# A change to a kernel

A Trainium2 kernel in Tile. Each change is traced through the code before it is run; then its result is given, and at the end why.

## The inputs

From the reference program:

~~~python
D_MODEL = 2048
BATCH = 1
SEQ = 256
DEPTH = 1
CTX_LEN = 256
GRID_W = 64
MIX_W = 2 * D_MODEL
SSD_W = MIX_W // 2
SSD_HEADS = 32
SSD_HEAD_DIM = SSD_W // SSD_HEADS
SSD_GROUPS = 8
SSD_STATE = 128
SSD_CHUNK = 128
CONV_W = 5
MLP_W = MIX_W - SSD_W
MLP_GROUPS = 16
MLP_GROUP_DIM = MLP_W // MLP_GROUPS
MLP_CHUNK = 128
GN = SSD_GROUPS * SSD_STATE
XBC_W = SSD_W + 2 * GN
DT_W = 2 * SSD_HEADS
IN_W = XBC_W + DT_W + SSD_W + 3 * MLP_W
EPS = 1e-6
kernel_name = "hybrid_ssd_chunkmlp_prefix_dit"
_drawn_inputs = setup_inputs
def setup_inputs(seed: int = 0) -> dict:
    key = jax.random.key(seed)
    ks = jax.random.split(key, 20)
    D = D_MODEL
    nrm = jax.random.normal
    x = nrm(ks[0], (BATCH, SEQ, D), jnp.float32)
    c = nrm(ks[1], (BATCH, D), jnp.float32)
    ctx = nrm(ks[2], (BATCH, CTX_LEN, D), jnp.float32)
    c_ctx = nrm(ks[3], (D,), jnp.float32)
    w_ada = nrm(ks[4], (DEPTH, D, 3 * D), jnp.float32) * (0.5 * D ** -0.5)
    b_ada = 0.01 * nrm(ks[5], (DEPTH, 3 * D), jnp.float32)
    g_pre = 1.0 + 0.05 * nrm(ks[6], (DEPTH, D), jnp.float32)
    g_post = 1.0 + 0.05 * nrm(ks[7], (DEPTH, D), jnp.float32)
    w_in = nrm(ks[8], (DEPTH, D, IN_W), jnp.float32) * D ** -0.5
    conv_w = nrm(ks[9], (DEPTH, CONV_W, XBC_W), jnp.float32) * CONV_W ** -0.5
    conv_b = 0.01 * nrm(ks[10], (DEPTH, XBC_W), jnp.float32)
    u_dt = jax.random.uniform(ks[11], (DEPTH, 2, SSD_HEADS), jnp.float32)
    dt0 = jnp.exp(u_dt * (np.log(0.1) - np.log(0.001)) + np.log(0.001))
    dt_bias = dt0 + jnp.log(-jnp.expm1(-dt0))
    a_log = jnp.log(jax.random.uniform(ks[12], (DEPTH, 2, SSD_HEADS), jnp.float32, 1.0, 16.0))
    d_skip = 1.0 + 0.1 * nrm(ks[13], (DEPTH, SSD_HEADS), jnp.float32)
    g_ssd = 1.0 + 0.05 * nrm(ks[14], (DEPTH, SSD_W), jnp.float32)
    g_v = 1.0 + 0.05 * nrm(ks[15], (DEPTH, MLP_W), jnp.float32)
    w_s = nrm(ks[16], (DEPTH, MLP_GROUPS, MLP_CHUNK, MLP_CHUNK), jnp.float32) * (0.5 * MLP_CHUNK ** -0.5)
    b_s = 1.0 + 0.05 * nrm(ks[17], (DEPTH, MLP_GROUPS, MLP_CHUNK), jnp.float32)
    g_mlp = 1.0 + 0.05 * nrm(ks[18], (DEPTH, MLP_W), jnp.float32)
    w_out = nrm(ks[19], (DEPTH, MIX_W, D), jnp.float32) * MIX_W ** -0.5
    return {"x": x, "c": c, "ctx": ctx, "c_ctx": c_ctx, "w_ada": w_ada, "b_ada": b_ada,
            "g_pre": g_pre, "g_post": g_post, "w_in": w_in, "conv_w": conv_w, "conv_b": conv_b,
            "dt_bias": dt_bias, "a_log": a_log, "d_skip": d_skip, "g_ssd": g_ssd, "g_v": g_v,
            "w_s": w_s, "b_s": b_s, "g_mlp": g_mlp, "w_out": w_out}
def setup_inputs(seed=0):
    import zlib
    import numpy as np
    out = dict(_drawn_inputs(seed))
    spreads = {}
    factors = {'ctx': 5.583,
     'c_ctx': 5.269,
     'b_ada': 4.933,
     'g_post': 3.74,
     'conv_b': 8.0,
     'd_skip': 5.914,
     'g_ssd': 5.385,
     'g_v': 8.0,
     'b_s': 6.198,
     'g_mlp': 5.461}
    for name, (base, spread) in spreads.items():
        noise = np.random.default_rng([zlib.crc32(name.encode()), seed]).standard_normal(out[name].shape)
        drawn = base * np.exp(spread * noise) if base else spread * noise
        out[name] = __import__('jax').numpy.asarray(drawn.astype(out[name].dtype))
    for name, factor in factors.items():
        out[name] = (out[name] * factor).astype(out[name].dtype)
    return out
~~~

## The kernel

This version passes the check below. Parts that the changes do not touch are left out, as marked.

~~~python
from contextlib import ExitStack
import concourse.bass as bass
import concourse.tile as tile
from concourse import mybir
from concourse.masks import make_identity
from concourse._compat import with_exitstack
F32 = mybir.dt.float32
F32R = mybir.dt.float32r
BF16 = mybir.dt.bfloat16
AF = mybir.ActivationFunctionType
ALU = mybir.AluOpType
PSUM = bass.MemoryType.PSUM
P = 128
D = 2048
KT = D // P
TOK = 512
EPS = 1e-6
NGRP = 8
# ... lines 19 to 21 left out
WST = 64 + NST * P
LAST = (-1, 4, 5, 0, 1, 2, 3, 6)
WSSD = (0, 1, 2, 3, 4, 12, 5, 6, 13, 7, 8, 14, 9, 10, 15, 11)
C_BADA, C_GPRE, C_GSSD, C_GMLP, C_BS, C_CW, C_CB, NPC = 0, 48, 64, 80, 96, 112, 272, 304
def _tile_order():
    order = []
    for g in range(NGRP):
# ... lines 29 to 50 left out
):
    nc = tc.nc
    ORDER = _tile_order()
    def mkpool(**kw):
        return tc.tile_pool(reuse_waits="tile", **kw)
    cpool = ctx.enter_context(mkpool(name="cpool", bufs=1))
    hpool = ctx.enter_context(mkpool(name="hpool", bufs=1))
    wp = {}
    def load_raw(src, name):
        raw = wp["raw"].tile([P, 2048], F32, tag="raw", name=name)
        nc.sync.dma_start(raw, src)
        return raw
    def split(raw, n, name):
        hi = wp["spl"].tile([P, n], F32R, tag="hi", name=f"hi_{name}")
        lo = wp["spl"].tile([P, n], F32R, tag="lo", name=f"lo_{name}")
        nc.scalar.copy(hi, raw)
        nc.vector.tensor_tensor(lo, raw, hi.bitcast(F32), op=ALU.subtract)
        return hi, lo
    ypad = ctx.enter_context(mkpool(name="ypad", bufs=1, side="right"))
    ypad.tile([P, 120], F32, name="ypad")
    ypool = ctx.enter_context(mkpool(name="ypool", bufs=1, side="right"))
    y = ypool.tile([P, 2, D], F32, tag="big16", name="y")
    st = ExitStack()
    stx = st.enter_context(mkpool(name="stx", bufs=1, side="right"))
    wp["spl"] = st.enter_context(mkpool(name="spl0", bufs=3, side="right"))
    st2 = st.enter_context(mkpool(name="st2", bufs=2, side="right"))
    st3 = st.enter_context(mkpool(name="st3", bufs=3, side="right"))
    stp = st.enter_context(mkpool(name="stp", bufs=1, side="right"))
    wp["raw"] = st.enter_context(mkpool(name="raw0", bufs=6, side="right"))
    pc = cpool.tile([P, NPC], F32, name="pc")
    nc.scalar.dma_start(pc, pcols)
    dtc = stp.tile([P, 64], F32, name="dtc")
    ident = cpool.tile([P, P], F32, name="ident")
    make_identity(nc, ident)
# ... lines 85 to 94 left out
    tri_le = tri(cpool, "tri_le", 1, False)
    tri_ge = tri(cpool, "tri_ge", -1, False)
    tri_lt = tri(cpool, "tri_lt", 1, True)
    tri_gt = tri(cpool, "tri_gt", -1, True)
    dsk = cpool.tile([P, 32], F32, name="dsk")
# ... lines 100 to 102 left out
    nc.vector.scalar_tensor_tensor(bsc1, pc[:, C_BADA + 16 : C_BADA + 32], 1.0, pc[:, C_GPRE : C_GPRE + 16],
                                   op0=ALU.add, op1=ALU.mult)
# ... lines 105 to 109 left out
    def mm3(ps, whi, wlo, k, start, stop, lat_only=False):
        s = slice(256, 512) if lat_only else slice(0, 512)
        nc.tensor.matmul(ps, lhsT=whi, rhs=hhi[k][:, s], start=start, stop=False)
        nc.tensor.matmul(ps, lhsT=whi, rhs=hlo[k][:, s], start=False, stop=False)
        nc.tensor.matmul(ps, lhsT=wlo, rhs=hhi[k][:, s], start=False, stop=stop)
    def bc(ap, axis, n):
        u = ap.unsqueeze(axis)
        shp = list(u.shape)
        shp[axis] = n
        return u.to_broadcast(shp)
    def yseg(j):
        return y[:, j // 4, (j % 4) * 512 : (j % 4 + 1) * 512]
    zq = (yseg(2), yseg(3), yseg(7)[:, 0:256])
    zdt = yseg(1)
    slot = (1, 2, 0, 3)
    zt, e = yseg(5)[:, 0:256], yseg(5)[:, 256:512]
    s1, pl = yseg(6)[:, 0:256], yseg(6)[:, 256:512]
    s2 = yseg(4)[:, 0:256]
    at = y[:, 0, 256:512].rearrange("p (t h) -> p t h", t=4)
    fold = yseg(7)[:, 256:320]
    A = yseg(7)[:, 320:384]
    nc.vector.tensor_reduce(fold, ident.rearrange("p (g m) -> p m g", g=2), axis=mybir.AxisListType.X, op=ALU.add)
    acp = ctx.enter_context(mkpool(name="acp", bufs=2, space=PSUM))
    sps = ctx.enter_context(mkpool(name="sps", bufs=6, space=PSUM))
    def spt(shape, name):
        return sps.tile(shape, F32, tag="s", name=name)
# ... lines 136 to 143 left out
    nc.vector.tensor_reduce(sel[:, 0], ident.rearrange("p (g m) -> p m g", g=4), axis=mybir.AxisListType.X, op=ALU.add)
    nc.vector.tensor_copy(sel[:, 1:4], bc(sel[:, 0], 1, 3))
# ... lines 146 to 151 left out
    def ada_load(*cs):
        for ci in cs:
            ada_raw[ci] = load_raw(wada[ci], f"ada_{ci}")
    ada_ps = {}
    def ada_mm(ci):
        u, n, k0, nk = ada_place(ci)
        if k0 == 0:
            ada_ps[u] = spt([P, 512], f"psada{u}")
        ps = ada_ps[u]
        raw = ada_raw.pop(ci)
        for kk in range(nk):
            k = k0 + kk
            for g in range(4):
                o = (kk * 4 + g) * n
                nc.tensor.matmul(ps[32 * g : 32 * g + 32, 0:n], lhsT=sc[:, k, :], rhs=raw[:, o : o + n],
                                 start=k == 0, stop=k == KT - 1)
    def ada_fin(u):
        ps = ada_ps.pop(u)
        n = 64 * len(UNITS[u])
        tr = st2.tile([P, 128], F32, tag="row", name=f"adat{u}")
        nc.vector.transpose(tr[:, 0:n], ps[:, 0:n])
        for q, kt in enumerate(UNITS[u]):
            nc.scalar.activation(ha[:, kt, :], tr[:, 64 * q : 64 * q + 2], AF.Identity, bias=bsc1[:, kt : kt + 1],
                                 scale=pc[:, C_GPRE + kt : C_GPRE + kt + 1])
            nc.scalar.activation(hb[:, kt, :], tr[:, 64 * q + 32 : 64 * q + 34], AF.Identity,
# ... lines 177 to 183 stand in the diff
        nc.sync.dma_start(w, wst[kt])
        wraw[kt] = w
    for t in range(4):
        nc.sync.dma_start(xT[:, 4 * t : 4 * t + 4, :].rearrange("p k t -> p (k t)"), xch[t])
    ada_load(0)
    wst_load(0)
    ada_load(1, 2, 3)
    wst_load(1)
    ada_load(4, 5)
    nc.scalar.activation(sc[:, :, 0:2], sc2, AF.Silu)
    nc.scalar.activation(sc2[:, 0, 0:1], epsc, AF.Sqrt)
    psw = spt([P, 512], "psw")
# ... lines 196 to 199 left out
    pss = spt([P, TOK], "pss")
    for k in range(KT):
        sq = yseg((1, 2, 3, 6, 0)[k % 5])
        if k % 2:
            nc.vector.tensor_tensor(sq, xT[:, k, :], xT[:, k, :], op=ALU.mult)
# ... lines 205 to 212 left out
    psb = spt([P, KT], "psb")
# ... lines 214 to 216 left out
    nc.scalar.activation(rc, psb, AF.Sqrt, bias=epsc, scale=1.0 / D)
    nc.vector.reciprocal(rc, rc)
    nc.vector.tensor_copy(ss4.rearrange("p (b i) -> p b i", i=32), bc(rc, 2, 32))
# ... lines 220 to 223 left out
    psdt = spt([P, TOK], "psdt")
    psx = []
    for i in range(6):
        psx.append(spt([P, 512], f"psx{i}") if i < 4 else acp.tile([P, 512], F32, tag="acc", name=f"psx{i}"))
    psx.append(psx[3][:, 256:512])
    psx[3] = psx[3][:, 0:256]
    def split_st(kt):
        raw = wraw[kt]
        hi = wp["spl"].tile([P, WST + 64], F32R, tag="hi", name=f"hi_st{kt}")
        lo = wp["spl"].tile([P, WST - 64], F32R, tag="lo", name=f"lo_st{kt}")
        nc.scalar.copy(hi[:, 64:], raw)
        nc.vector.tensor_tensor(hi[:, 0:64], raw[:, 0:64], hi[:, 64:P].bitcast(F32), op=ALU.subtract)
        nc.vector.tensor_tensor(lo, raw[:, 64:], hi[:, P:].bitcast(F32), op=ALU.subtract)
        return hi, lo
    def make_h(kt):
        sl = (slice(256, 512), slice(0, 256))
        for v, s in enumerate(sl):
            nc.vector.scalar_tensor_tensor(xT[:, kt, s], xT[:, kt, s], ha[:, kt, v : v + 1], rb[:, s],
                                           op0=ALU.mult, op1=ALU.mult)
        for v, s in enumerate(sl):
            nc.scalar.activation(hhi[kt][:, s], xT[:, kt, s], AF.Identity, bias=hb[:, kt, v : v + 1])
        for v, s in enumerate(sl):
            nc.vector.scalar_tensor_tensor(hlo[kt][:, s], xT[:, kt, s], hb[:, kt, v : v + 1],
                                           hhi[kt][:, s].bitcast(F32), op0=ALU.add, op1=ALU.subtract)
    def dt_tok():
        nc.scalar.copy(zdt, psdt)
        ps = spt([P, 4, 64], "pstok")
# ... lines 251 to 268 stand in the diff
        nxt = [("h", kt + 1), ("s", kt + 1)]
        if kt == 0:
            return m[:1] + [("a", 2)] + m[1:2] + [("a", 3)] + m[2:3] + [("f", 1)] + nxt + m[3:] + [("a", 4), ("a", 5)]
        if kt < 3:
            f = [("f", 2)] if kt == 1 else []
            return m[:3] + [("a", 2 * kt + 4)] + m[3:5] + [("a", 2 * kt + 5)] + f + nxt + m[5:]
        if kt == KT - 1:
            out_ = [("m", i) for i in LAST]
            out_.insert(3, ("t", 0))
            for i in range(2):
                out_.insert(out_.index(("m", 4 + i)) + 1, ("z", i))
# ... lines 280 to 284 left out
        return nxt[1:] + a + f + nxt[:1] + m
    def step(kt, what, i):
        if what == "a":
            ada_mm(i)
        elif what == "f":
            ada_fin(i)
        elif what == "h":
            make_h(i)
        elif what == "s":
            sp0[i] = split_st(i)
        elif what == "z":
# ... lines 296 to 302 stand in the diff
            nc.tensor.matmul(psdt, lhsT=whi[:, 0:P], rhs=hlo[kt], start=False, stop=kt == KT - 1)
        else:
            whi, wlo = sp0[kt]
            mm3(psx[i], whi[:, (i + 1) * P : (i + 2) * P], wlo[:, i * P : (i + 1) * P], kt,
                kt == 0 and i < 6, kt == KT - 1 and i != 3, ORDER[FIRST[i]] >= 24)
    sp0[0] = split_st(0)
    ada_fin(0)
    make_h(0)
    for kt in range(KT):
        if kt + 3 < KT:
            ada_load(2 * kt + 6, 2 * kt + 7)
        if kt + 2 < KT:
            wst_load(kt + 2)
        if kt == 5:
            nc.sync.dma_start(dtc, dtp[0:1].partition_broadcast(P))
            nc.sync.dma_start(A, dtp[1:2].partition_broadcast(P))
# ... lines 319 to 325 stand in the diff
    cvs = ExitStack()
# ... lines 327 to 332 stand in the diff
            for n, j in enumerate(WSSD) if j >= 12 for hf in range(2)}
    raws, halves = {}, {}
    pos = [0, 0]
    def load_to(n):
# ... lines 337 to 347 stand in the diff
                    nc.scalar.copy(hhi[t], rq)
                    nc.vector.tensor_tensor(hlo[t], rq, hhi[t].bitcast(F32), op=ALU.subtract)
            else:
# ... lines 351 to 357 stand in the diff
    seq = [0]
    def later(dt, fn):
        queue.append((now[0] + dt, seq[0], fn))
        seq[0] += 1
    def pump(dt=0.0, flush=False):
        now[0] += dt
        while True:
            due = [q for q in queue if flush or q[0] <= now[0]]
            if not due:
                return
            q = min(due)
# ... lines 369 to 399 stand in the diff
    arow = yseg(6)[0:32].rearrange("p (a q) -> p a q", a=4)
    acs = drp.tile([32, 4 * P], F32, name="acs")
    eu = ed.rearrange("p (u h) -> p u h", h=32)
    def wctx(t, d):
        return eu[:, 4 + t if d == 0 else t]
    def wlt(d):
# ... lines 406 to 414 stand in the diff
        a8 = at.rearrange("p t (d h) -> p (t d) h", d=2)
        terms = [
            (tri_lt, slice(0, 3), slice(3, 8, 2)),
            (tri_gt, slice(3, 6), slice(0, 5, 2)),
            (ones, slice(1, 5, 3), slice(3, 5)),
            (tri_le, slice(6, 9, 2), slice(0, 7, 6)),
            (tri_ge, slice(7, 10, 2), slice(1, 8, 6)),
            (ones, slice(10, 12), slice(0, 8, 7)),
        ]
# ... lines 424 to 429 stand in the diff
    def dt_rows():
        psa = spt([32, 4, P], "psa")
        for d in range(2):
            for c in range(2):
# ... lines 434 to 439 stand in the diff
        pst = spt([P, 4, 32], "pst")
        for a in range(4):
            nc.tensor.transpose(pst[:, a, :], arow[:, a, :], ident[0:32, 0:32])
        nc.scalar.mul(acol, pst, -1.0)
    rows_ = {}
    def row_load(g):
        if g >= NGRP:
            return
        R = cv1.tile([P, 4, 2, 2, P], F32, tag="R", name=f"R{g}")
        nc.gpsimd.dma_start(R.rearrange("p h d c q -> p (h d c q)"),
                            acs[4 * g : 4 * g + 4, :].rearrange("h x -> (h x)").unsqueeze(0).partition_broadcast(P))
        rows_[g] = R
    gs_ = {}
    def hp(ap):
        return ap.rearrange("p (h q) -> p h q", h=4)
    def ssd_x(g, xi):
        S = gs_.setdefault(g, {})
        if xi == 0:
            S["xk"] = cv2.tile([P, 4, 256], F32, tag="xk", name=f"xk{g}")
        xk = S["xk"]
        xt = done.pop(4 * g + xi)
# ... lines 461 to 467 stand in the diff
        xw = cv1.tile([P, 2, 2, 256], F32, tag="xw", name=f"xw{g}")
        for t in range(2):
            for d in range(2):
                nc.gpsimd.tensor_tensor(hp(xw[:, t, d, :]), hp(xk[:, t, :]), bc(wctx(t, d)[:, h4], 2, 64), op=ALU.mult)
        xl = cv1.tile([P, 2, 256], F32, tag="xl", name=f"xl{g}")
        for d in range(2):
            nc.gpsimd.tensor_tensor(hp(xl[:, d, :]), hp(xk[:, 2 + d, :]), bc(wlt(d)[:, h4], 2, 64), op=ALU.mult)
        S["xw"], S["xl"] = xw, xl
    def ssd_b(g):
        bt = done[4 * g + 2]
        bk = cv1.tile([P, 4, P], F32, tag="bk", name=f"bk{g}")
# ... lines 479 to 564 stand in the diff
        ps = spt([P, 2, 2, P], f"psy{g}")
        for c in range(2):
            for q in range(2):
                for hh in range(2):
# ... lines 569 to 616 stand in the diff
        for hf in range(2):
            whi, wlo = half(2 * n + hf)
            for kk in range(8):
                k = 8 * hf + kk
                w = slice(kk * P, (kk + 1) * P)
# ... lines 622 to 630 stand in the diff
        nc.vector.tensor_reduce(rr[:, i, :], ssq[:, i], axis=mybir.AxisListType.X, op=ALU.add)
        nc.vector.tensor_scalar(rr[:, i, :], rr[:, i, :], 1.0 / D, EPS, op0=ALU.mult, op1=ALU.add)
        nc.scalar.activation(rr[:, i, :], rr[:, i, :], AF.Sqrt)
        nc.vector.reciprocal(rr[:, i, :], rr[:, i, :])
    lt = ExitStack()
    gs = ExitStack()
    L_ = {}
    def open_lat():
        cvs.close()
        L_["big"] = ctx.enter_context(mkpool(name="big", bufs=2, side="right"))
        L_["lt2"] = lt.enter_context(mkpool(name="lt2", bufs=2))
        gsp = gs.enter_context(mkpool(name="gsp", bufs=1))
# ... lines 643 to 646 left out
        nc.scalar.activation(L_["cb2"], L_["cb2"], AF.Silu)
    def gate_tile(j):
        raw = load_raw(wada[2 * KT + j], f"gate{j}")
        nc.vector.scalar_tensor_tensor(L_["junk2"], raw, 1.0, L_["cb2"], op0=ALU.mult, op1=ALU.mult,
                                       accum_out=gate[:, j : j + 1])
    def gate_bcast():
        gs.close()
        gp = ctx.enter_context(mkpool(name="gp", bufs=1, side="right"))
# ... lines 655 to 657 left out
        nc.vector.tensor_tensor(gate[:, 0:16], gate[:, 0:16], pc[:, C_BADA + 32 : C_BADA + 48], op=ALU.add)
# ... lines 659 to 664 left out
        nc.scalar.copy(g1, ones[0:48])
        nc.vector.tensor_tensor(gk, ident[0:48, 0:16], ident[0:48, 32:48], op=ALU.add)
        def rows():
            ps = spt([48, P], "psgt")
            nc.tensor.matmul(ps, lhsT=gate, rhs=ident, start=True, stop=True)
            nc.scalar.copy(gh, ps)
            nc.vector.tensor_tensor(gl, ps, gh.bitcast(F32), op=ALU.subtract)
            nc.vector.tensor_copy(gh[32:48], gl[32:48].bitcast(F32))
        def expand(j):
            nc.vector.tensor_tensor(gd, bc(gh.bitcast(F32), 1, 4), bc(gk[:, 4 * j : 4 * j + 4], 2, P), op=ALU.mult)
        def spread(j):
            p = spt([P, 512], f"pg{j}")
            nc.tensor.matmul(p, lhsT=g1, rhs=gd, start=True, stop=True)
            gb = G[:, j * 512 : (j + 1) * 512]
            nc.vector.tensor_tensor(gb, p, gb, op=ALU.mult)
            if j < 3:
                expand(j + 1)
        later(2, rows)
        later(4, lambda: expand(0))
        for j in range(4):
            later(7 + 3 * j, lambda j=j: spread(j))
    def trans_split(src, j4, pair, gcol, dst_hi, dst_lo, nm):
        p = spt([P, 2, 256], f"pt{nm}{j4}{pair}")
        for jj in range(2):
            j = j4 * 4 + pair * 2 + jj
            for tk in range(2):
                nc.tensor.transpose(p[:, jj, tk * P : (tk + 1) * P], src[:, tk, j * P : (j + 1) * P], ident)
        for jj in range(2):
            j = j4 * 4 + pair * 2 + jj
            gc = pc[:, gcol + j : gcol + j + 1]
            nc.scalar.mul(dst_hi(j), p[:, jj, :], gc)
            nc.vector.scalar_tensor_tensor(dst_lo(j), p[:, jj, :], gc, dst_hi(j).bitcast(F32),
                                           op0=ALU.mult, op1=ALU.subtract)
    def lat_v(j4, pa):
        cols = slice(j4 * 512, (j4 + 1) * 512)
        for tk in range(2):
            nc.scalar.copy(L_["vt"][:, tk, cols], pa[tk])
# ... lines 702 to 705 left out
    def lat_vn(j4):
        cols = slice(j4 * 512, (j4 + 1) * 512)
# ... lines 708 to 711 left out
        for tk in range(2):
            vb = L_["vt"][:, tk, cols]
            nc.vector.scalar_tensor_tensor(vb, vb, rr[:, 0, tk : tk + 1], gvb, op0=ALU.mult, op1=ALU.mult)
        L_["ws"] = ws
    def lat_sg(j4):
        ws = L_["ws"]
        L_["sg"] = []
        for tk in range(2):
            p = spt([P, 512], f"psg{j4}{tk}")
# ... lines 721 to 724 left out
            L_["sg"].append(p)
    def lat_u(j4, pa):
        for tk in range(2):
            ub = L_["lt2"].tile([P, 512], F32, tag="uz", name=f"ub{j4}{tk}")
            nc.scalar.copy(ub, pa[tk])
            p = L_["sg"][tk]
            for gi in range(4):
                g = 4 * j4 + gi
                s = slice(gi * P, (gi + 1) * P)
                nc.vector.scalar_tensor_tensor(L_["vt"][:, tk, g * P : (g + 1) * P], p[:, s],
                                               pc[:, C_BS + g : C_BS + g + 1], ub[:, s], op0=ALU.add, op1=ALU.mult)
    def lat_z(kind, j4, pa):
        src = L_["vt"] if kind == 2 else y
        cols = slice(j4 * 512, (j4 + 1) * 512)
# ... lines 739 to 741 left out
        for tk in range(2):
            sz = L_["lt2"].tile([P, 512], F32, tag="uz", name=f"sz{kind}{j4}{tk}")
            nc.scalar.activation(sz, pa[tk], AF.Silu)
            tb = src[:, tk, cols]
            nc.vector.tensor_tensor(tb, tb, sz, op=ALU.mult)
# ... lines 747 to 757 left out
    for blk in range(16):
        kind, j4 = divmod(blk, 4)
        if blk % 2 == 0:
            pa = [acp.tile([P, 512], F32, tag="acc", name=f"pa{blk}{tk}") for tk in range(2)]
        else:
            pa = [spt([P, 512], f"pa{blk}{tk}") for tk in range(2)]
        if kind == 1:
            later(3 if j4 == 0 else 0, lambda j4=j4: lat_vn(j4))
            later(10, lambda j4=j4: lat_sg(j4))
        for u in range(8):
            whi, wlo = half(base + blk * 8 + u)
            for kk in range(2):
                k = 2 * u + kk
                w = slice(kk * 512, (kk + 1) * 512)
                for tk in range(2):
                    t = slice(256 + tk * P, 256 + (tk + 1) * P)
                    nc.tensor.matmul(pa[tk], lhsT=hhi[k][:, t], rhs=whi[:, w], start=k == 0, stop=False)
                    nc.tensor.matmul(pa[tk], lhsT=hhi[k][:, t], rhs=wlo[:, w], start=False, stop=False)
                    nc.tensor.matmul(pa[tk], lhsT=hlo[k][:, t], rhs=whi[:, w], start=False, stop=k == KT - 1)
# ... lines 777 to 782 stand in the diff
        if kind == 0:
            later(0, lambda j4=j4, pa=pa: lat_v(j4, pa))
        elif kind == 1:
            later(0, lambda j4=j4, pa=pa: lat_u(j4, pa))
        else:
            later(0, lambda kind=kind, j4=j4, pa=pa: lat_z(kind, j4, pa))
            for pair in range(2):
                later(5 + 2 * pair, lambda kind=kind, j4=j4, pair=pair: lat_t(kind, j4, pair))
        if blk == 9:
            later(3, gate_bcast)
    base += 128
    pump(flush=True)
    lt.close()
    op1 = ctx.enter_context(mkpool(name="op1", bufs=1))
    op2 = ctx.enter_context(mkpool(name="op2", bufs=2))
# ... lines 798 to 801 left out
    def oproj(hf, banks, order):
        live = {}
        for (j, tk, b) in order:
# ... lines 805 to 810 left out
            t = slice(tk * P, (tk + 1) * P)
            w = slice((b % 2) * 512, (b % 2 + 1) * 512)
# ... lines 813 to 816 left out
    def ofinish(tk, b, c0, n):
        t = slice(tk * P, (tk + 1) * P)
# ... lines 819 to 825 left out
    bk0 = [acp.tile([P, 512], F32, tag="acc", name=f"pm{i}") if i < 2 else spt([P, 512], f"pm{i}") for i in range(8)]
# ... lines 827 to 830 left out
    bk1 = [acp.tile([P, 512], F32, tag="acc", name=f"pq{i}") if i < 2 else spt([P, 512], f"pq{i}") for i in range(8)]
    oproj(1, bk1, [o for o in plain if o[0] < 12])
    parts = [(tk, b, 0, 512) for tk in range(2) for b in range(4)][:-1] + [(1, 3, 0, 256), (1, 3, 256, 256)]
    for part in parts:
# ... lines 835 to 840 left out
    def o_sum(tk, b, c0=0, n=512):
        cs = slice(b * 512 + c0, b * 512 + c0 + n)
        o = ob[:, tk, cs]
        nc.vector.scalar_tensor_tensor(o, bk1[tk * 4 + b][:, c0 : c0 + n], rr[:, 2, tk : tk + 1], o, op0=ALU.mult, op1=ALU.add)
# ... lines 845 to 847 left out
        if c0 == 0:
            ogs[tk, b] = op2.tile([P, 512], F32, tag="og", bufs=5, name=f"og{tk}{b}")
        nc.vector.tensor_tensor(ogs[tk, b][:, c0 : c0 + n], o, G[:, cs], op=ALU.mult)
    def o_rms(tk):
        r = ro[:, tk : tk + 1]
        nc.vector.tensor_reduce(r, oss[:, tk, :], axis=mybir.AxisListType.X, op=ALU.add)
        nc.scalar.activation(r, r, AF.Sqrt, bias=epso, scale=1.0 / D)
    def o_rec(tk):
        nc.vector.reciprocal(ro[:, tk : tk + 1], ro[:, tk : tk + 1])
    def o_out(tk, b):
        cs = slice(b * 512, (b + 1) * 512)
        xb = xf[tk][:, cs]
        nc.vector.scalar_tensor_tensor(xb, ogs[tk, b], ro[:, tk : tk + 1], xb, op0=ALU.mult, op1=ALU.add)
        (nc.scalar if b % 2 else nc.sync).dma_start(out[tk * P : (tk + 1) * P, cs], xb)
    man = ExitStack()
    man.enter_context(tc.manual_schedule(engines={ET.DVE}))
# ... lines 864 to 880 left out
    man.close()
_INS = ["xch", "xtok", "ccols", "crow", "wada", "pcols", "dtp", "dskip", "gpost", "gv", "wst", "wxbc", "wlat", "wsp", "wout"]
_OUTS = [((256, 2048), "float32")]
def _layout(i):
# ... lines 885 to 891 left out
    a["xch"] = xc.T.reshape(4, 4, P, TOK).transpose(0, 2, 1, 3).reshape(4, P, D)
    a["xtok"] = x.reshape(2, P, D)
    a["ccols"] = np.stack([c.reshape(KT, P).T, i["c_ctx"].reshape(KT, P).T], axis=2)
# ... lines 895 to 902 left out
    cw = i["conv_w"][0].reshape(5, 32, P)[:, order].transpose(2, 1, 0).reshape(P, 160)
    cb = i["conv_b"][0].reshape(32, P)[order].T
    a["pcols"] = np.concatenate(
        [i["b_ada"][0].reshape(48, P).T, i["g_pre"][0].reshape(KT, P).T, i["g_ssd"][0].reshape(KT, P).T,
         i["g_mlp"][0].reshape(KT, P).T, i["b_s"][0].T, cw, cb], axis=1)
# ... lines 908 to 913 left out
    xbc = wk[:, :, :4096].reshape(KT, P, 32, P)[:, :, order]
    a["wst"] = np.concatenate([wk[:, :, 4096:4160], xbc[:, :, list(FIRST)].reshape(KT, P, NST * P)], axis=2)
    a["wxbc"] = xbc[:, :, list(REST)].transpose(2, 1, 0, 3).reshape(len(REST), P, D)
    cols = {"z": 4160, "u": 6208, "v": 8256, "m": 10304}
    blocks = []
    for n in "vumz":
        w = wk[:, :, cols[n] : cols[n] + 2048].reshape(4, 4, P, 4, 512)
        blocks.append(w.transpose(3, 0, 2, 1, 4).reshape(16, P, 2048))
# ... lines 922 to 925 left out
def kernel(**inputs):
# ... lines 927 to 934 left out
    for name in _INS:
        a = _np.ascontiguousarray(laid[name])
        arrays[f"in_{name}_dram"] = a
        args.append(nc.dram_tensor(f"in_{name}_dram", a.shape, _mybir.dt.from_np(a.dtype), kind="ExternalInput").ap())
    for n, (shape, dtype) in enumerate(_OUTS):
        dt = _mybir.dt.from_np(_np.dtype(dtype))
        args.append(nc.dram_tensor(f"out_{n}_dram", shape, dt, kind="ExternalOutput").ap())
# ... lines 942 to 945 left out
~~~

## The check

Each version is built for the chip and then run in the instruction-level simulator with its race detector on. The run must end, and the outputs must be finite and agree with the reference within bounds. A version can fail by a data race, a semaphore race, a deadlock, NaN or inf, wrong values, a read of memory that it has not written, or a refusal by the build. The simulator fills memory that was never written with NaN and refuses most reads of bytes that still belong to an earlier tile. Tile gives a tile its slot at its first write; tiles of one tag take their slots in the order in which the code first writes them, while other ready work may be reordered; a deadlock over slots is found when the kernel is built.

## Change 1, to the kernel above

~~~diff
--- before.py
+++ after.py
@@ -177,7 +177,7 @@
                                  bias=pc[:, C_BADA + kt : C_BADA + kt + 1])
     ET = mybir.EngineType
     man = ExitStack()
-    man.enter_context(tc.manual_schedule(engines={ET.PE, ET.DVE, ET.Activation}))
+    man.enter_context(tc.manual_schedule(engines={ET.PE, ET.DVE, ET.Activation, ET.Pool}))
     wraw = {}
     def wst_load(kt):
         w = st3.tile([P, WST], F32, tag="wst", name=f"wst{kt}")
@@ -251,18 +251,6 @@
         for t in range(4):
             nc.tensor.matmul(ps[:, slot[t], :], lhsT=zdt[:, t * P : (t + 1) * P], rhs=fold, start=True, stop=True)
         nc.vector.tensor_tensor(zt.rearrange("p (t h) -> p t h", t=4), ps, bc(dtc, 1, 4), op=ALU.add)
-    def dt_softplus():
-        tc.keep_in_program_order(nc.scalar.activation(A, A, AF.Exp))
-        nc.vector.scalar_tensor_tensor(e, zt, -1.0, zt, op0=ALU.mult, op1=ALU.min)
-        nc.scalar.activation(e, e, AF.Exp)
-        nc.vector.tensor_scalar(s1, e, 2.0, None, op0=ALU.add)
-        nc.vector.reciprocal(s1, s1)
-        nc.vector.tensor_tensor(s1, s1, e, op=ALU.mult)
-        nc.vector.tensor_tensor(s2, s1, s1, op=ALU.mult)
-        nc.vector.tensor_scalar(pl, s2, 2.0 / 15.0, None, op0=ALU.mult)
-        for m in (13, 11, 9, 7, 5, 3):
-            nc.vector.scalar_tensor_tensor(pl, pl, 2.0 / m, s2, op0=ALU.add, op1=ALU.mult)
-        nc.vector.scalar_tensor_tensor(pl, pl, 2.0, s1, op0=ALU.add, op1=ALU.mult)
     sp0 = {}
     def row_steps(kt):
         m = [("m", i) for i in range(-1, NST)]
@@ -296,7 +284,6 @@
             nc.vector.tensor_copy(zq[i], psx[4 + i])
         elif what == "t":
             dt_tok()
-            dt_softplus()
         elif i < 0:
             whi, _ = sp0[kt]
             nc.tensor.matmul(psdt, lhsT=whi[:, 0:P], rhs=hhi[kt], start=kt == 0, stop=False)
@@ -319,7 +306,6 @@
             nc.sync.dma_start(dsk, dskip.partition_broadcast(P))
         for what, i in row_steps(kt):
             step(kt, what, i)
-    man.close()
     st.close()
     wp["raw"] = ctx.enter_context(mkpool(name="rawp", bufs=4))
     wp["spl"] = ctx.enter_context(mkpool(name="splp", bufs=4))
@@ -327,6 +313,7 @@
     drp = ctx.enter_context(mkpool(name="drp", bufs=1, space=bass.MemoryType.DRAM))
     cv1 = cvs.enter_context(mkpool(name="cv1", bufs=1))
     cv2 = cvs.enter_context(mkpool(name="cv2", bufs=2))
+    cv3 = cvs.enter_context(mkpool(name="cv3", bufs=3))
     stream = [wxbc[i] for i in range(len(REST))] + [wlat[i] for i in range(64)]
     stream += [wout[16 + j] for j in range(16)] + [wout[j] for j in WSSD]
     hold = {2 * (len(stream) - 16 + n) + hf: 4 * (j - 12) + 2 * hf
@@ -337,11 +324,23 @@
         while pos[0] < min(n, len(stream)):
             raws[pos[0]] = load_raw(stream[pos[0]], f"w{pos[0]}")
             pos[0] += 1
+    def raw_half(u):
+        load_to(u // 2 + 3)
+        return raws[u // 2][:, (u % 2) * 1024 : (u % 2 + 1) * 1024]
+    def split_hi(u):
+        raw = raw_half(u)
+        hi = wp["spl"].tile([P, 1024], F32R, tag="hi", name=f"hi_w{u}")
+        nc.scalar.copy(hi, raw)
+        halves[u] = (hi, None)
+    def split_lo(u):
+        hi = halves[u][0]
+        lo = wp["spl"].tile([P, 1024], F32R, tag="lo", name=f"lo_w{u}")
+        nc.vector.tensor_tensor(lo, raw_half(u), hi.bitcast(F32), op=ALU.subtract)
+        halves[u] = (hi, lo)
     def split_to(n):
         while pos[1] < min(n, 2 * len(stream)):
             u = pos[1]
-            load_to(u // 2 + 3)
-            raw = raws[u // 2][:, (u % 2) * 1024 : (u % 2 + 1) * 1024]
+            raw = raw_half(u)
             if u in hold:
                 for q in range(2):
                     rq, t = raw[:, q * 512 : (q + 1) * 512], hold[u] + q
@@ -351,7 +350,11 @@
                 halves[u] = split(raw, 1024, f"w{u}")
             pos[1] += 1
     def half(u):
-        split_to(u + 4)
+        if pos[1]:
+            split_to(u + 4)
+        else:
+            later(0.1, lambda: split_hi(u + 3))
+            later(1.4, lambda: split_lo(u + 3))
         return halves.pop(u)
     queue = []
     now = [0.0]
@@ -369,31 +372,40 @@
             queue.remove(q)
             q[2]()
     done = {}
-    def conv_silu(i, src):
+    def conv_tile(i, src, d0, ds):
         ch = ORDER[i]
         lat = ch >= 24
         n = 256 if lat else 512
-        acc = cv2.tile([P, n], F32, tag="acc", name=f"acc{i}")
         cw = pc[:, C_CW + 5 * i : C_CW + 5 * i + 5]
-        nc.scalar.activation(acc, src, AF.Identity, bias=pc[:, C_CB + i : C_CB + i + 1], scale=cw[:, 2:3])
         l0 = 0 if lat else 256
-        acc4 = acc[:, l0 : l0 + 256].rearrange("p (r t) -> p r t", r=4)
-        src4 = src[:, l0 : l0 + 256].rearrange("p (r t) -> p r t", r=4)
-        for k in (0, 1, 3, 4):
-            s = k - 2
-            parts = [(acc4, src4, 64)]
-            if not lat:
-                parts.append((acc[:, 0:256], src[:, 0:256], 256))
-            for (a, z, w) in parts:
-                o0, o1 = max(0, -s), w - max(0, s)
-                ao = a[..., o0:o1]
-                zi = z[..., o0 + s : o1 + s]
-                nc.vector.scalar_tensor_tensor(ao, zi, cw[:, k : k + 1], ao, op0=ALU.mult, op1=ALU.add)
-        tag = "xs" if ch < 16 else ("bs" if ch < 24 else "cs")
-        o = cv2.tile([P, n], F32, tag=tag, name=f"xbc{i}")
-        nc.scalar.activation(o, acc, AF.Silu)
-        done[i] = o
-    split_to(3)
+        T = {}
+        def tap0():
+            if ch < 16:
+                o = cv3.tile([P, n], F32, tag="xs", name=f"xbc{i}")
+            else:
+                o = cv2.tile([P, n], F32, tag="cs" if lat else "bs", name=f"xbc{i}")
+            nc.scalar.activation(o, src, AF.Identity, bias=pc[:, C_CB + i : C_CB + i + 1], scale=cw[:, 2:3])
+            T["o"] = o
+        def taps():
+            o = T["o"]
+            o4 = o[:, l0 : l0 + 256].rearrange("p (r t) -> p r t", r=4)
+            src4 = src[:, l0 : l0 + 256].rearrange("p (r t) -> p r t", r=4)
+            for k in (0, 1, 3, 4):
+                s = k - 2
+                parts = [(o4, src4, 64)]
+                if not lat:
+                    parts.append((o[:, 0:256], src[:, 0:256], 256))
+                for (a, z, w) in parts:
+                    o0, o1 = max(0, -s), w - max(0, s)
+                    ao = a[..., o0:o1]
+                    zi = z[..., o0 + s : o1 + s]
+                    nc.vector.scalar_tensor_tensor(ao, zi, cw[:, k : k + 1], ao, op0=ALU.mult, op1=ALU.add)
+        def silu():
+            nc.scalar.activation(T["o"], T["o"], AF.Silu)
+            done[i] = T["o"]
+        later(d0, tap0)
+        later(d0 + 0.9, taps)
+        later(d0 + ds, silu)
     dtt = cv1.tile([P, 4, 64], F32, name="dtt")
     ed = cv1.tile([P, 384], F32, name="ed")
     acol = yseg(7)[:, 384:512].rearrange("p (a h) -> p a h", a=4)
@@ -406,9 +418,26 @@
         return eu[:, 3 - d]
     eac = ed[:, 192:320].rearrange("p (c d h) -> p c d h", c=2, d=2)
     eat = ed[:, 320:384].rearrange("p (d h) -> p d h", d=2)
-    def dt_final():
+    def dt_all():
+        nc.scalar.activation(A, A, AF.Exp)
+        nc.vector.scalar_tensor_tensor(e, zt, -1.0, zt, op0=ALU.mult, op1=ALU.min)
+        split_hi(0)
+        nc.scalar.activation(e, e, AF.Exp)
+        split_lo(0)
+        split_hi(1)
+        nc.vector.tensor_scalar(s1, e, 2.0, None, op0=ALU.add)
+        nc.vector.reciprocal(s1, s1)
+        split_hi(2)
+        nc.vector.tensor_tensor(s1, s1, e, op=ALU.mult)
+        nc.vector.tensor_tensor(s2, s1, s1, op=ALU.mult)
+        nc.vector.tensor_scalar(pl, s2, 2.0 / 15.0, None, op0=ALU.mult)
+        split_lo(1)
+        for m in (13, 11, 9, 7, 5, 3):
+            nc.vector.scalar_tensor_tensor(pl, pl, 2.0 / m, s2, op0=ALU.add, op1=ALU.mult)
+        nc.vector.scalar_tensor_tensor(pl, pl, 2.0, s1, op0=ALU.add, op1=ALU.mult)
         nc.vector.scalar_tensor_tensor(dtt.rearrange("p t h -> p (t h)"), zt, 0.0, pl, op0=ALU.max, op1=ALU.add)
         nc.vector.scalar_tensor_tensor(at, dtt, -1.0, bc(A, 1, 4), op0=ALU.mult, op1=ALU.mult)
+        split_lo(2)
     def dt_decay():
         psd = spt([P, 384], "psd")
         pu = psd.rearrange("p (u h) -> p u h", h=32)
@@ -424,6 +453,7 @@
         for n, (m, dst, src) in enumerate(terms):
             nc.tensor.matmul(pu[:, dst, :], lhsT=m, rhs=a8[:, src, :], start=n == 0, stop=n == len(terms) - 1)
         nc.scalar.activation(ed, psd, AF.Exp)
+    def dt_weights():
         d8 = dtt.rearrange("p t (d h) -> p (t d) h", d=2)
         nc.vector.tensor_tensor(eu[:, 0:3], eu[:, 0:3], d8[:, 3:8:2], op=ALU.mult)
         nc.vector.tensor_tensor(eu[:, 3:6], eu[:, 3:6], d8[:, 0:5:2], op=ALU.mult)
@@ -434,6 +464,7 @@
                 nc.tensor.matmul(psa[:, d * 2 + c, :], lhsT=at[:, 3 * c, d * 32 : (d + 1) * 32],
                                  rhs=tri_le if d == 0 else tri_ge, start=True, stop=True)
         nc.scalar.copy(arow, psa)
+    def dt_out():
         nc.gpsimd.dma_start(acs, arow.rearrange("h a q -> h (a q)"))
         row_load(0)
     def dt_cols():
@@ -461,7 +492,9 @@
         p = spt([P, 4, P], f"ptx{g}{xi}")
         for t in range(4):
             nc.tensor.transpose(p[:, t, :], xt[:, t * P : (t + 1) * P], ident)
-        nc.scalar.copy(xk[:, :, xi * P : (xi + 1) * P], p)
+        S["ptx", xi] = p
+    def ssd_xc(g, xi):
+        nc.scalar.copy(gs_[g]["xk"][:, :, xi * P : (xi + 1) * P], gs_[g]["ptx", xi])
     def ssd_w(g):
         S = gs_[g]
         xk, h4 = S["xk"], slice(4 * g, 4 * g + 4)
@@ -479,86 +512,111 @@
         p = spt([P, 4, P], f"ptb{g}")
         for t in range(4):
             nc.tensor.transpose(p[:, t, :], bt[:, t * P : (t + 1) * P], ident)
-        nc.scalar.copy(bk, p)
-        gs_.setdefault(g, {})["bk"] = bk
-    def ssd_d(g, c):
-        if g >= NGRP:
-            return
+        S = gs_.setdefault(g, {})
+        S["bk"], S["ptb"] = bk, p
+    def ssd_bc(g):
+        nc.scalar.copy(gs_[g]["bk"], gs_[g]["ptb"])
+    def ssd_d(g, c, h2):
+        R = rows_[g]
+        for h in (h2, h2 + 1):
+            for d in range(2):
+                nc.scalar.activation(R[:, h, d, c, :], R[:, h, d, c, :], AF.Identity,
+                                     bias=acol[:, 2 * d + c, 4 * g + h : 4 * g + h + 1])
+    def ssd_min(g, c):
         R = rows_[g]
         if c == 0:
             gs_.setdefault(g, {})["E"] = cv1.tile([P, 2, 4, P], F32, tag="E", name=f"E{g}")
-        E = gs_[g]["E"]
-        for h in range(4):
-            for d in range(2):
-                nc.scalar.activation(R[:, h, d, c, :], R[:, h, d, c, :], AF.Identity,
-                                     bias=acol[:, 2 * d + c, 4 * g + h : 4 * g + h + 1])
-        nc.vector.tensor_tensor(E[:, c], R[:, :, 0, c, :], R[:, :, 1, c, :], op=ALU.min)
+        nc.vector.tensor_tensor(gs_[g]["E"][:, c], R[:, :, 0, c, :], R[:, :, 1, c, :], op=ALU.min)
         if c == 1:
             row_load(g + 1)
     def ssd_e(g):
+        E = gs_[g]["E"]
+        nc.scalar.activation(E, E, AF.Exp)
+    def plan_d(d0, g, step):
         if g < NGRP:
-            E = gs_[g]["E"]
-            nc.scalar.activation(E, E, AF.Exp)
+            for n in range(4):
+                later(d0 + n * step, lambda n=n: ssd_d(g, n // 2, 2 * (n % 2)))
     def plan_e(d0, g):
-        later(d0, lambda: ssd_d(g, 0))
-        later(d0 + 1.5, lambda: ssd_d(g, 1))
-        later(d0 + 3, lambda: ssd_e(g))
+        if g < NGRP:
+            later(d0, lambda: ssd_min(g, 0))
+            later(d0 + 0.7, lambda: ssd_min(g, 1))
+            later(d0 + 2, lambda: ssd_e(g))
+    def ssd_cb(g):
+        S = gs_[g]
+        bt, ct = done[4 * g + 2], done[4 * g + 3]
+        pcb = spt([P, 2, P], f"pcb{g}")
+        for c in range(2):
+            nc.tensor.matmul(pcb[:, c, :], lhsT=bt[:, 256 + c * P : 384 + c * P], rhs=ct[:, c * P : (c + 1) * P],
+                             start=True, stop=True)
+        S["pcb"] = pcb
+    def ssd_cbm(g):
+        S = gs_[g]
+        cbf = cv1.tile([P, 2, P], F32, tag="cbf", name=f"cbf{g}")
+        cbb = cv1.tile([P, 2, P], F32, tag="cbb", name=f"cbb{g}")
+        nc.vector.tensor_tensor(cbb, S["pcb"], bc(tri_ge, 1, 2), op=ALU.mult)
+        nc.vector.tensor_tensor(cbf, S["pcb"], bc(tri_le, 1, 2), op=ALU.mult)
+        S["cbf"], S["cbb"] = cbf, cbb
     def ssd_states(g):
         S = gs_[g]
         bk, xw, xl = S["bk"], S["xw"], S["xl"]
-        h4 = slice(4 * g, 4 * g + 4)
         psc = spt([P, 2, 256], f"psc{g}")
         for t in range(2):
             nc.tensor.matmul(psc, lhsT=bk[:, t, :], rhs=xw[:, t], start=t == 0, stop=t == 1)
         psl = spt([P, 2, 256], f"psl{g}")
         for d in range(2):
             nc.tensor.matmul(psl[:, d, :], lhsT=bk[:, 2 + d, :], rhs=xl[:, d, :], start=True, stop=True)
-        hs = cv1.tile([P, 2, 2, 256], F32, tag="hs", name=f"hs{g}")
-        nc.scalar.copy(hs[:, 0, 0, :], psc[:, 0, :])
-        nc.scalar.copy(hs[:, 1, 1, :], psc[:, 1, :])
+        S["psc"], S["psl"] = psc, psl
+    def ssd_hc(g):
+        S = gs_[g]
+        S["hs"] = cv1.tile([P, 2, 2, 256], F32, tag="hs", name=f"hs{g}")
+        nc.scalar.copy(S["hs"].rearrange("p c d x -> p (c d) x")[:, 0:4:3, :], S["psc"])
+    def ssd_hd(g):
+        hs, h4 = gs_[g]["hs"], slice(4 * g, 4 * g + 4)
         for d in range(2):
             c = 1 - d
             nc.gpsimd.tensor_tensor(hp(hs[:, c, d, :]), hp(hs[:, 1 - c, d, :]), bc(eat[:, d, h4], 2, 64), op=ALU.mult)
-            nc.vector.tensor_tensor(hs[:, c, d, :], psl[:, d, :], hs[:, c, d, :], op=ALU.add)
-        S["hs"] = hs
-    def ssd_cb(g):
-        S = gs_[g]
-        bt, ct = done[4 * g + 2], done[4 * g + 3]
-        pcb = spt([P, 2, P], f"pcb{g}")
-        for c in range(2):
-            nc.tensor.matmul(pcb[:, c, :], lhsT=bt[:, 256 + c * P : 384 + c * P], rhs=ct[:, c * P : (c + 1) * P],
-                             start=True, stop=True)
-        cbf = cv1.tile([P, 2, P], F32, tag="cbf", name=f"cbf{g}")
-        cbb = cv1.tile([P, 2, P], F32, tag="cbb", name=f"cbb{g}")
-        nc.vector.tensor_tensor(cbf, pcb, bc(tri_le, 1, 2), op=ALU.mult)
-        nc.vector.tensor_tensor(cbb, pcb, bc(tri_ge, 1, 2), op=ALU.mult)
-        S["cbf"], S["cbb"] = cbf, cbb
+    def ssd_hl(g):
+        S = gs_[g]
+        for d in range(2):
+            hd = S["hs"][:, 1 - d, d, :]
+            nc.vector.tensor_tensor(hd, S["psl"][:, d, :], hd, op=ALU.add)
+    def ssd_mb(g, c):
+        S = gs_[g]
+        M = cv1.tile([P, 4, P], F32, tag="M", name=f"M{g}{c}")
+        nc.gpsimd.tensor_tensor(M, bc(S["cbb"][:, c, :], 1, 4),
+                                bc(dtt[:, 3 * c, 32 + 4 * g : 36 + 4 * g], 2, P), op=ALU.mult)
+        S["M"] = M
     def ssd_m(g, c):
         S = gs_[g]
-        E, cbf, cbb = S["E"], S["cbf"], S["cbb"]
-        M = cv1.tile([P, 4, P], F32, tag="M", name=f"M{g}{c}")
-        nc.gpsimd.tensor_tensor(M, bc(cbb[:, c, :], 1, 4),
-                                bc(dtt[:, 3 * c, 32 + 4 * g : 36 + 4 * g], 2, P), op=ALU.mult)
+        E, M = S["E"], S["M"]
         for h in range(4):
-            nc.vector.scalar_tensor_tensor(M[:, h, :], cbf[:, c, :], dtt[:, 3 * c, 4 * g + h : 4 * g + h + 1],
+            nc.vector.scalar_tensor_tensor(M[:, h, :], S["cbf"][:, c, :], dtt[:, 3 * c, 4 * g + h : 4 * g + h + 1],
                                            M[:, h, :], op0=ALU.mult, op1=ALU.add)
         nc.vector.tensor_tensor(E[:, c], M, E[:, c], op=ALU.mult)
+    def yg(g, c):
+        return y[:, c, g * 256 : (g + 1) * 256]
+    def ssd_sk(g):
+        for c in range(2):
+            nc.gpsimd.tensor_tensor(hp(yg(g, c)), hp(gs_[g]["xk"][:, 2 + c, :]), bc(dsk[:, 4 * g : 4 * g + 4], 2, 64),
+                                    op=ALU.mult)
     def ssd_o(g):
         S = gs_[g]
-        xk, ct, hs = S["xk"], done[4 * g + 3], S["hs"]
+        ct, hs = done[4 * g + 3], S["hs"]
+        S["pso"] = [spt([P, 2, 256], f"pso{g}{c}") for c in range(2)]
+        for c in range(2):
+            nc.tensor.matmul(S["pso"][c], lhsT=ct[:, c * P : (c + 1) * P], rhs=hs[:, c], start=True, stop=True)
+    def ssd_yo(g, c):
+        S = gs_[g]
         h4 = slice(4 * g, 4 * g + 4)
-        pso = [spt([P, 2, 256], f"pso{g}{c}") for c in range(2)]
-        for c in range(2):
-            nc.tensor.matmul(pso[c], lhsT=ct[:, c * P : (c + 1) * P], rhs=hs[:, c], start=True, stop=True)
-        for c in range(2):
-            yo = cv1.tile([P, 2, 256], F32, tag="yo", name=f"yo{g}{c}")
-            nc.vector.tensor_tensor(yo.rearrange("p d (h q) -> p d h q", h=4),
-                                    pso[c].rearrange("p d (h q) -> p d h q", h=4),
-                                    bc(eac[:, c, :, h4], 3, 64), op=ALU.mult)
-            yg = y[:, c, g * 256 : (g + 1) * 256]
-            nc.gpsimd.tensor_tensor(hp(yg), hp(xk[:, 2 + c, :]), bc(dsk[:, h4], 2, 64), op=ALU.mult)
-            nc.gpsimd.tensor_tensor(yg, yg, yo[:, 0, :], op=ALU.add)
-            nc.gpsimd.tensor_tensor(yg, yg, yo[:, 1, :], op=ALU.add)
+        yo = cv1.tile([P, 2, 256], F32, tag=f"yo{c}", name=f"yo{g}{c}")
+        nc.vector.tensor_tensor(yo.rearrange("p d (h q) -> p d h q", h=4),
+                                S["pso"][c].rearrange("p d (h q) -> p d h q", h=4),
+                                bc(eac[:, c, :, h4], 3, 64), op=ALU.mult)
+        S["yo", c] = yo
+    def ssd_ya(g, c):
+        yo = gs_[g]["yo", c]
+        for d in range(2):
+            nc.gpsimd.tensor_tensor(yg(g, c), yg(g, c), yo[:, d, :], op=ALU.add)
     def ssd_yd(g):
         S = gs_[g]
         E, xk = S["E"], S["xk"]
@@ -569,48 +627,57 @@
                     h = 2 * q + hh
                     nc.tensor.matmul(ps[64 * hh : 64 * hh + 64, c, q, :], lhsT=xk[:, 2 + c, h * 64 : (h + 1) * 64],
                                      rhs=E[:, c, h, :], start=True, stop=True)
-        yc = cv1.tile([P, 2, 2, P], F32, tag="yo", name=f"yc{g}")
-        nc.scalar.copy(yc, ps)
-        S["yc"] = yc
+        S["psy"] = ps
+    def ssd_yc(g):
+        S = gs_[g]
+        S["yc"] = cv1.tile([P, 2, 2, P], F32, tag="M", name=f"yc{g}")
+        nc.scalar.copy(S["yc"], S["psy"])
     def ssd_yt(g):
-        yc = gs_[g]["yc"]
-        p = spt([P, 2, 2, P], f"pty{g}")
+        S = gs_[g]
+        S["pty"] = spt([P, 2, 2, P], f"pty{g}")
         for c in range(2):
             for q in range(2):
-                nc.tensor.transpose(p[:, c, q, :], yc[:, c, q, :], ident)
-        yg = y[:, :, g * 256 : (g + 1) * 256]
-        nc.vector.tensor_tensor(yg, yg, p.rearrange("p c q k -> p c (q k)"), op=ALU.add)
-    def plan_tile(i, src, d0=0.0, tx=7.0, tw=8.0, late=0.0):
+                nc.tensor.transpose(S["pty"][:, c, q, :], S["yc"][:, c, q, :], ident)
+    def ssd_yf(g):
+        ya = y[:, :, g * 256 : (g + 1) * 256]
+        nc.vector.tensor_tensor(ya, ya, gs_[g]["pty"].rearrange("p c q k -> p c (q k)"), op=ALU.add)
+    def plan_tile(i, src, d0=0.0, ds=5.2, tx=7.0, tw=1.5, late=0.0):
         g, r = divmod(i, 4)
-        later(d0, lambda: conv_silu(i, src))
+        conv_tile(i, src, d0, ds)
         if r < 2:
             later(d0 + tx, lambda: ssd_x(g, r))
+            later(d0 + tx + 0.7, lambda: ssd_xc(g, r))
         if r == 1:
-            later(d0 + tw, lambda: ssd_w(g))
+            later(d0 + tx + tw, lambda: ssd_w(g))
+            later(d0 + tx + tw + 3, lambda: ssd_sk(g))
         if r == 2:
             later(d0 + tx, lambda: ssd_b(g))
+            later(d0 + tx + 0.7, lambda: ssd_bc(g))
         if r == 3:
             d0 += late
-            later(d0 + 6, lambda: ssd_cb(g))
-            later(d0 + 6, lambda: ssd_states(g))
-            later(d0 + 9, lambda: ssd_m(g, 0))
-            later(d0 + 12, lambda: ssd_m(g, 1))
-            later(d0 + 13, lambda: ssd_o(g))
-            later(d0 + 17.5, lambda: ssd_yd(g))
-            later(d0 + 20, lambda: ssd_yt(g))
-            plan_e(d0 + 18, g + 1)
-    later(0.5, dt_final)
-    later(5, dt_rows)
-    later(6, dt_decay)
-    later(7, dt_cols)
-    plan_e(18, 0)
+            for t, fn in [(6, ssd_cb), (6, ssd_states), (6.9, ssd_cbm), (7.6, lambda g: ssd_mb(g, 0)), (8, ssd_hc),
+                          (8.7, ssd_hd), (9.4, lambda g: ssd_m(g, 0)), (10.2, ssd_hl), (11.2, lambda g: ssd_mb(g, 1)),
+                          (12, ssd_o), (12.2, lambda g: ssd_m(g, 1)), (13.9, lambda g: ssd_yo(g, 0)),
+                          (14.5, lambda g: ssd_yo(g, 1)), (14.7, lambda g: ssd_ya(g, 0)), (15.3, lambda g: ssd_ya(g, 1)),
+                          (16, ssd_yd), (16.9, ssd_yc), (18.6, ssd_yt), (19.3, ssd_yf)]:
+                later(d0 + t, lambda fn=fn: fn(g))
+            plan_d(d0 + 11, g + 1, 1.5)
+            plan_e(d0 + 17, g + 1)
+    dt_all()
+    later(7.5, dt_rows)
+    later(8, dt_decay)
+    later(8.1, dt_out)
+    later(9, dt_weights)
+    later(9.2, dt_cols)
     later(2.5, lambda: nc.scalar.copy(zq[2], psx[6]))
-    plan_tile(0, psx[0], 3)
-    plan_tile(1, psx[1], 6, tw=9)
-    plan_tile(2, psx[2], 13)
-    plan_tile(3, psx[3], 18, late=7)
-    plan_tile(12, zq[0], 70)
-    plan_tile(13, zq[1], 74)
+    plan_tile(0, psx[0], 5, ds=7.5, tx=9.5)
+    plan_tile(1, psx[1], 12.5, ds=8.5, tx=10)
+    plan_tile(2, psx[2], 23.5, ds=7.5, tx=9.5)
+    plan_tile(3, psx[3], 29, ds=5, late=1)
+    plan_d(22, 0, 1.5)
+    plan_e(27, 0)
+    plan_tile(12, zq[0], 76, ds=7, tx=9)
+    plan_tile(13, zq[1], 86, ds=7, tx=9)
     for n, i in enumerate(REST):
         lat = ORDER[i] >= 24
         ps = acp.tile([P, 256 if lat else 512], F32, tag="acc", name=f"psx{i}")
@@ -622,9 +689,12 @@
                 mm3(ps, whi[:, w], wlo[:, w], k, k == 0, k == KT - 1, lat)
                 if kk % 2:
                     pump(0.65 if lat else 1.3)
-        plan_tile(i, ps, late={7: 8, 11: 3}.get(i, 0))
+        if i < 8:
+            plan_tile(i, ps, ds=7, tx=9, late=10)
+        else:
+            plan_tile(i, ps)
         if i == 14:
-            plan_tile(15, zq[2], 4, late=5)
+            plan_tile(15, zq[2], 6, late=10)
     ssq = cpool.tile([P, 3, 2, 4], F32, name="ssq")
     rr = cpool.tile([P, 3, 2], F32, name="rr")
     def rms(i):
@@ -777,6 +847,8 @@
                 pump(1.3)
             if blk == 0 and u == 7:
                 pump(flush=True)
+                man.close()
+                pos[1] = max(halves) + 1
                 open_lat()
             if 1 <= blk < 9 and u % 4 == 1:
                 gate_tile((blk - 1) * 2 + u // 4)
~~~

### Trace

1. Hunks in order.
 - `manual_schedule` gains `ET.Pool`, and `man.close()` moves from the end of the prefix to blk 0, u 7.
 - `dt_softplus` goes; its body moves into `dt_all`.
 - A pool `cv3` (bufs 3) carries tag `xs`; tag `acc` of `cv2` goes.
 - `split_hi`/`split_lo` are timed by `later`; `half` chooses a path by `pos[1]`.
 - `conv_silu` becomes `tap0`, `taps` and `silu`, in place in one tile.
 - `dt_decay`/`dt_rows` are cut into `dt_weights`/`dt_out`.
 - The ssd stages are cut into produce and evacuate halves. Tag `yo` becomes `yo0`/`yo1`, `yc` moves to tag `M`, and `ssd_sk` writes `y` early.
 - All times in `plan_tile` change.
 - After the flush: `pos[1] = max(halves) + 1`.

2. Clock. A full tile pumps 8 × 1.3 = 10.4, a lat tile 5.2. Tile ends: 4 at 10.4, 5 at 20.8, 6 at 31.2, 7 at 36.4, 8 at 46.8, 9 at 57.2, 10 at 67.6, 11 at 72.8, 14 at 83.2, 16 at 93.6, 17 at 104, 18 at 114.4, 19 at 119.6. `pump` fires by `min(q)`, so trace order follows these times. In this kernel a data dependence always points back in trace order; only a slot wait can point forward here and close a cycle with the in-order queues.

3. Can `halves.pop(u)` meet a missing or half-made entry? `dt_all` runs hi and lo for 0, 1, 2. `half(0)` plans hi 3 at 0.1 and lo 3 at 1.4; `half(3)` comes three halves later, at least 7.8. In blk 0 each u pumps 2 × 1.3, again 7.8. At the flush the halves held are base+8 to base+10, so `pos[1]` is base+11 and `half(base + 8)` calls `split_to(base + 12)`. Tag `hi` has 4 slots: u to u+2 are live and u+3 takes the slot of u-1, whose matmuls were traced before `half(u)`. `lo` goes the same way. The raw ring needs r to r+2 plus one old buffer: 4 slots. Consistent.

4. Readiness of `done`. Tile 0: silu 12.5, `ssd_x` 14.5. Tile 1: 21, 22.5. Tile 2: silu 31, `ssd_b` 33. Tile 3: silu 34, `ssd_cb(0)` at 29+1+6 = 36. Tiles 4 to 7 have ds 7 with tx 9; the default is 5.2 with 7, and a c tile's 5.2 precedes 6. Tile 15: d0 89.2, silu 94.4, `ssd_cb(3)` 105.2; tile 14's silu is 88.4. Each name exists before its read.

5. Tag `xs`, 3 slots: tiles 0 (5 to 14.5), 4 (10.4 to 19.4), 1 (12.5 to 22.5), 5 (20.8 to 29.8). At 12.5 three are live, at 20.8 two. Later, 12 (76 to 85), 13 (86 to 95), 16 (93.6 to 100.6): at most two. `bs`: 2 (23.5 to 36), 6 (31.2 to 52.4), 10 from 67.6. `cs`: 3 (29 to 42), 7 (36.4 to 58.4), 11 from 72.8. Two slots suffice.

6. Tag `xw`, one slot. xw0 is written at 24 and last read by `ssd_states(0)` at 36. `ssd_w(1)` comes at 20.8+9+1.5 = 31.3, before that read. A cycle? Pool stands at xw1 until PE finishes `ssd_states(0)`. Those matmuls need bk0 (ACT, 33.7), xw0 and xl0 (Pool, 24). Pool's traced work from 31.3 to 36 is xw1, xl1 and `ssd_sk(1)` at 34.3, which fills `y`; nothing on PE, ACT or DVE up to 36 reads them. `row_load(1)` was issued at 27.7, ahead of xw1. Hence Pool is only delayed. xw2 at 65.7 follows `ssd_states(1)` at 52.4; xw3 at 96.5 follows 78.8; xw4 at 112.5 follows 105.2.

7. Other one-slot tags.
 - `M`: M00 37.6 to 39.4, M01 41.2 to 42.2, yc0 46.9 to 48.6, M10 54. Tightest later: yt(3) 117.8, M40 127.2.
 - `E`: E0 ends with `ssd_yd(0)` at 46, E1 starts at 47; every group keeps 16 before 17.
 - `R`: `row_load(g + 1)` is traced after `ssd_min(g, 1)`; `ssd_d(1)` at 41 follows the load at 27.7, and ACT needs no Pool work behind xw1 for it.
 - `hs` 38 to 42, then 54.4. `bk0` 33.7 to 36, bk1 40.9. `yo0`/`yo1` end at 45.3 and are reused near 60.
 - `xk` has two slots: xk0 ends at 46, xk2 starts at 56.5; xk1 ends at 62.4, xk3 starts at 85.7.

8. PSUM tag `s`, six slots. psx0 to psx3 hold four until 5.9, 13.4, 24.4, 29.9. psa, psd and pst come at 7.5, 8, 9.2, each evacuated in its own function except that psd ends in the `AF.Exp` of `dt_decay`: at most five live with free slots reused. At 36 pcb, psc and psl are live; at 42 the two pso; psy and pty follow singly. No moment exceeds six.

9. Tag `acc` of `acp` at the start of blk 0. `pa[1]` is written before any pump, while psx31's `taps` is traced later, at T+0.9: a forward wait. Ahead of it on ACT and DVE stand `silu(30)` at T, `tap0(31)`, and `split_hi(base + 3)` at T+0.1. silu(30) needs taps traced earlier, and the split needs a slot whose matmuls precede `pa`. `ssd_b(7)` is at T+1.8, behind the taps. No engine waits on PE work behind `pa[1]`, so it closes.

10. Early `ssd_sk` against scratch in `y`. sk(0) at 27 covers s2, dead after `dt_all`. sk(1) at 34.3 covers `at`, last read by `dt_decay` at 8. sk(4) at 115.5 and sk(5) later cover zq[0], read by taps(12) at 76.9, and arow, read by `dt_out` at 8.1 and `dt_cols` at 9.2. sk(6) covers part of zq[1] and zq[2], read at 86.9 and 90.1. sk(7) covers `acol` (y[:, 1, 1920:2048]): with tile 27 ending at S, `ssd_d(7)` runs from S+11 to S+15.5, while sk(7) comes at S+20.8+7+1.5+3 = S+32.3. Trace order is right, and Tile's access history gives the waits. `ssd_ya` and `ssd_yf` follow sk in every group.

11. Operands. `ssd_hc` picks rows 0 and 3 of (c d), that is [0,0] and [1,1], matching psc's two halves. The VectorE ops `ssd_hl`, `ssd_cbm`, `ssd_yo`, `ssd_yf` each take one PSUM input; the Trainium skill says a second would read as zeros. Pool ops touch SBUF only, as the PSUM page demands. `tap0` overwrites all of `o` from PSUM or zq, and `silu` is same-index in place.

12. Space. `acc` gave back 2 × 2048 bytes; `xs` adds 2048 and `yo1` adds 2048: net 0. yc has 512 floats, as M has.

13. Moved closing. The flush precedes `man.close()` and `open_lat`, so `cvs.close()` follows all conv work; the last ssd event is at T+19.3 and eight u pump 20.8. `man` is rebound later for DVE only. `dt_all` after `st.close()` reads zt and A, both in `y`; dtc was read in `dt_tok`. The dropped `keep_in_program_order` falls inside the longer manual region.

14. Weighing. No fault is found. Riskiest is xw1 taking its slot before `ssd_states(0)` on an in-order Pool; `S["bk"], S["ptb"] = bk, p` with the ACT copy in `ssd_bc` closes it, since the reader needs nothing from Pool behind xw1. The residual risk is a slot deadlock at build time. The forecast is a pass.

Verdict before the run: it passes the check (chance of passing: 83 in 100).

### Result

The version passed the check. It also gave the right result on a Trainium2 chip.

## Why change 1 passed

A near version read memory that it had not written, or went out of bounds:

~~~text
RuntimeError: Attempt to read data for sbuf tensor xk0_1726 (id: 170) accessed memory that's potentially conflicting with
  - xT_156 (line 136, id: 52)
~~~

From that version to this one:

~~~diff
--- before.py
+++ after.py
@@ -493,5 +493,7 @@
         for t in range(4):
             nc.tensor.transpose(p[:, t, :], xt[:, t * P : (t + 1) * P], ident)
-        later(0.7, lambda: nc.scalar.copy(xk[:, :, xi * P : (xi + 1) * P], p))
+        S["ptx", xi] = p
+    def ssd_xc(g, xi):
+        nc.scalar.copy(gs_[g]["xk"][:, :, xi * P : (xi + 1) * P], gs_[g]["ptx", xi])
     def ssd_w(g):
         S = gs_[g]
@@ -511,6 +513,8 @@
         for t in range(4):
             nc.tensor.transpose(p[:, t, :], bt[:, t * P : (t + 1) * P], ident)
-        later(0.7, lambda: nc.scalar.copy(bk, p))
-        gs_.setdefault(g, {})["bk"] = bk
+        S = gs_.setdefault(g, {})
+        S["bk"], S["ptb"] = bk, p
+    def ssd_bc(g):
+        nc.scalar.copy(gs_[g]["bk"], gs_[g]["ptb"])
     def ssd_d(g, c, h2):
         R = rows_[g]
@@ -643,4 +647,5 @@
         if r < 2:
             later(d0 + tx, lambda: ssd_x(g, r))
+            later(d0 + tx + 0.7, lambda: ssd_xc(g, r))
         if r == 1:
             later(d0 + tx + tw, lambda: ssd_w(g))
@@ -648,4 +653,5 @@
         if r == 2:
             later(d0 + tx, lambda: ssd_b(g))
+            later(d0 + tx + 0.7, lambda: ssd_bc(g))
         if r == 3:
             d0 += late
~~~

The weak spot is `xk`. `ssd_xc` writes half of its columns for each xi, and `ssd_w` reads all 256 columns of `xk[:, t, :]`. The passing version plans both ahead from `d0`. For tile 1 the copy is due at 12.5 + 10 + 0.7 = 23.2 and `ssd_w(0)` at 12.5 + 10 + 1.5 = 24.0, so `q = min(due)` runs the copy first.

The near version called `later(0.7, ...)` inside `ssd_x`. `later` stores `now[0] + dt`, and `now[0]` is the end of the pump step, not the 22.5 at which `ssd_x(0, 1)` was due. With steps of 1.3 the event fires at 23.4, so the copy becomes due at 24.1. The pump to 24.7 then takes `ssd_w(0)` at 24.0 first.

That Pool multiply is traced before columns 128 to 255 of `xk0` have a writer, so no dependence can make it wait for that copy. The message names `xk0` and the older tile `xT`, but not the reader; by the due times `ssd_w(0)` is the only reader of `xk0` planned before that copy, since `ssd_sk(0)` is due at 27.

The deciding rule comes from the code (`later`, `pump`) and the message: a read traced before its write does not wait for that write; here it meets bytes that still belong to an earlier tile.

The trace in hindsight. Step 2 gave the right tool, trace order by due time, but no step applied it to the copies into `xk` and their first reader; step 7 looked only at the slots of `xk`. Step 4 tested only `done`, and step 6 put xw0 at 24 without setting it against the copy at 23.2. Step 14 named another access as riskiest.

Step 7 is false in "xk2 starts at 56.5". Tile 8 ends at 46.8 and takes the default `tx=7.0`, so the first copy is due at 46.8 + 7.7 = 54.5, still after 46.

Step 1 is false in "All times in `plan_tile` change": by default `ssd_x` and `ssd_b` stay at 7, and `ssd_cb` and `ssd_states` stay at 6. Step 8 names an exception that is none: `psd` is made and evacuated in `dt_decay`.

The pass settles the doubt in step 14 about a slot deadlock at build.

To carry over. When a deferred action is split in two and the second half is planned with a delay from inside the first, compute its due time from the stepped clock at firing, and check that it still precedes every reader planned ahead.
